# A change to a kernel

A Trainium2 kernel in Tile for eight cores. Each change is traced through the code before it is run; then its result is given, and at the end why.

## The inputs

From the reference program:

~~~python
D_MODEL = 2048
BATCH = 1
SEQ = 256
DEPTH = 1
CTX_LEN = 256
GRID_W = 64
RW_HEAD = 64
RW_WIDTH = D_MODEL // 2
RW_HEADS = RW_WIDTH // RW_HEAD
DECAY_LORA = 64
AAA_LORA = 64
CONV_W = 3
GN_EPS = 64e-5
MLA_HEADS = 8
QK_NOPE = 128
QK_ROPE = 64
QK_DIM = QK_NOPE + QK_ROPE
V_HEAD = 128
MLA_WIDTH = MLA_HEADS * V_HEAD
Q_LORA = 512
KV_LORA = 256
ROPE_BASE = 10000.0
Q_BLOCK = 128
EPS = 1e-6
IN_WIDTHS = (3 * RW_WIDTH,
             RW_WIDTH,
             2 * DECAY_LORA,
             2 * AAA_LORA,
             Q_LORA,
             KV_LORA,
             QK_ROPE,
             MLA_WIDTH,
             2 * D_MODEL)
IN_WIDTH = sum(IN_WIDTHS)
kernel_name = "hybrid_rwkv7_mla_prefix_dit_block"
f32 = jnp.float32
_drawn_inputs = setup_float32
def setup_float32(seed: int = 0) -> dict:
    key = jax.random.key(0)
    ks = iter(jax.random.split(key, 32))
    nrm = lambda shape, s: jax.random.normal(next(ks), shape, f32) * s
    D = D_MODEL
    conv_centre = jnp.array([0.0, 1.0, 0.0], f32)[None, :, None]
    return {
        "x": nrm((BATCH, SEQ, D), 1.0),
        "c": nrm((BATCH, D), 1.0),
        "ctx": nrm((BATCH, CTX_LEN, D), 1.0),
        "c_ctx": nrm((D,), 1.0),
        "norm_w": 1.0 + nrm((DEPTH, D), 0.05),
        "w_mod": nrm((DEPTH, D, 3 * D), 0.5 * D ** -0.5),
        "b_mod": nrm((DEPTH, 3 * D), 0.01),
        "w_in": nrm((DEPTH, D, IN_WIDTH), D ** -0.5),
        "conv_rkv": conv_centre + nrm((DEPTH, CONV_W, 3 * RW_WIDTH), 0.2),
        "w0": jax.random.uniform(next(ks), (DEPTH, 2, RW_WIDTH), f32, -4.0, 1.0),
        "w_decay_up": nrm((DEPTH, 2, DECAY_LORA, RW_WIDTH), 0.1 * DECAY_LORA ** -0.5),
        "a0": nrm((DEPTH, 2, RW_WIDTH), 0.5),
        "w_a_up": nrm((DEPTH, 2, AAA_LORA, RW_WIDTH), 0.5 * AAA_LORA ** -0.5),
        "k_k": 0.85 + nrm((DEPTH, RW_WIDTH), 0.05),
        "k_a": 1.0 + nrm((DEPTH, RW_WIDTH), 0.05),
        "r_k": nrm((DEPTH, RW_HEADS, RW_HEAD), 0.1),
        "ln_x_w": 1.0 + nrm((DEPTH, RW_WIDTH), 0.05),
        "ln_x_b": nrm((DEPTH, RW_WIDTH), 0.01),
        "q_norm_w": 1.0 + nrm((DEPTH, Q_LORA), 0.05),
        "w_uq": nrm((DEPTH, Q_LORA, MLA_HEADS * QK_DIM), Q_LORA ** -0.5),
        "kv_norm_w": 1.0 + nrm((DEPTH, KV_LORA), 0.05),
        "w_ukv": nrm((DEPTH, KV_LORA, MLA_HEADS * (QK_NOPE + V_HEAD)), KV_LORA ** -0.5),
        "q_gain": 1.0 + nrm((DEPTH, QK_DIM), 0.05),
        "k_gain": 1.0 + nrm((DEPTH, QK_DIM), 0.05),
        "w_branch_rwkv": nrm((DEPTH, RW_WIDTH, D), RW_WIDTH ** -0.5),
        "w_branch_mla": nrm((DEPTH, MLA_WIDTH, D), MLA_WIDTH ** -0.5),
        "w_out": nrm((DEPTH, D, D), D ** -0.5),
    }
def setup_float32(seed=0):
    import zlib
    import numpy as np
    out = dict(_drawn_inputs(seed))
    spreads = {}
    factors = {'c_ctx': 2.721,
     'norm_w': 3.056,
     'b_mod': 6.903,
     'w_decay_up': 64.0,
     'k_k': 200.0,
     'k_a': 5.99,
     'ln_x_w': 189.801,
     'ln_x_b': 200.0,
     'q_norm_w': 33.243,
     'w_uq': 6.361,
     'kv_norm_w': 34.882,
     'q_gain': 34.015,
     'k_gain': 34.458}
    for name, (base, spread) in spreads.items():
        noise = np.random.default_rng([zlib.crc32(name.encode()), seed]).standard_normal(out[name].shape)
        drawn = base * np.exp(spread * noise) if base else spread * noise
        out[name] = __import__('jax').numpy.asarray(drawn.astype(out[name].dtype))
    for name, factor in factors.items():
        out[name] = (out[name] * factor).astype(out[name].dtype)
    return out
def setup_inputs():
    return {k: jnp.asarray(v).astype(jnp.bfloat16) for k, v in setup_float32(0).items()}
~~~

## The kernel

This version passes the check below. Parts that the changes do not touch are left out, as marked.

~~~python
import numpy as np
import ml_dtypes
import concourse.bass as bass
import concourse.tile as tile
from concourse import mybir
ALL = ("core_a", "core_b", "hbm")
DUMP = None
def input_shard_spec():
    return {
        "w0": (None, None, ALL),
        "w_decay_up": (None, None, None, ALL),
        "a0": (None, None, ALL),
# ... lines 13 to 24 left out
def _consts():
    i = np.arange(128)
    same = (i[:, None] // 32) == (i[None, :] // 32)
# ... lines 28 to 37 left out
    bf = np.concatenate([c.astype(np.float32) for c in cols], 1).astype(ml_dtypes.bfloat16)
# ... lines 39 to 53 left out
    rope = np.stack([cos, sin], 1).reshape(2, 128, 2, 64).transpose(1, 0, 2, 3)
    return bf, masks.reshape(128, -1), f32c, np.ascontiguousarray(rope).astype(np.float32).reshape(128, -1)
def kernel(tc, ins, outs):
    nc = tc.nc
    bf = mybir.dt.bfloat16
# ... lines 59 to 61 left out
    OP = mybir.AluOpType
    V, A, G, T = nc.vector, nc.scalar, nc.gpsimd, nc.tensor
    SP = nc.sync
    GROUPS = [list(range(8))]
    pid = nc.partition_id()
    cb_np, cm_np, cf_np, rope_np = _consts()
    def dump(ap, name):
        if DUMP is not None:
            DUMP(tc, ap, name)
    def rsqrt(pool, out, v, n, name, iters=2, eng=None):
# ... lines 72 to 86 left out
    def broadcast(dst, src, stream):
        with tc.collective(replica_groups=GROUPS, shared_outs=[dst], sems=1, stream=stream) as cc:
            (recv,) = cc.sems
            inc = cc.remote_dma_broadcast_einops(dst, src, remote_sem=recv, repeat="R p f -> S p R f")
            cc.wait_inc(recv, inc, acquire=[dst])
    def after(inst, other, sync=True):
        tc.add_manual_dep(
            inst.ins, other.ins.name,
            mybir.DependencyInfo(
                mybir.DependencyClass.Sync if sync else mybir.DependencyClass.NoSync, mybir.DependencyReason.DATA
            ),
            reason="order",
        )
    cpool = tc.tile_pool(name="const", bufs=1)
    wpool = tc.tile_pool(name="wts", bufs=1)
    mpool = tc.tile_pool(name="main", bufs=1)
# ... lines 103 to 105 left out
    with cpool as cp, wpool as wp, mpool as mp, pspool as pp, manual:
        def ps(shape, dt=f32, tag="rw"):
            return pp.tile(shape, dt, tag=tag, bufs={"rw": 2, "rd": 2, "pj": 2, "ml": 2}[tag], name=tag)
        w_in = ins["w_in"][0].rearrange("(kt p) n -> p kt n", p=128)
        w_mod = ins["w_mod"][0].rearrange("(kt p) n -> p kt n", p=128)
        bm = ins["b_mod"][0]
        rowsA = mp.tile([32, 128], bf, name="rowsA")
        A.dma_start(out=rowsA[0:16, :], in_=ins["c"][0].rearrange("(r f) -> r f", f=128))
        A.dma_start(out=rowsA[16:32, :], in_=ins["c_ctx"][:].rearrange("(r f) -> r f", f=128))
        cb = cp.tile([128, cb_np.shape[1]], bf, name="cb")
        cbt = nc.inline_tensor(cb_np, name="cbt")
        A.dma_start(out=cb[:], in_=cbt[:, :])
        cf = cp.tile([128, 128], f32, name="cf")
        A.dma_start(out=cf[:], in_=nc.inline_tensor(cf_np, name="cft")[:, :])
# ... lines 120 to 130 left out
        for b in range(4):
            src = ins["x"][0] if b < 2 else ins["ctx"][0]
# ... lines 133 to 145 left out
        G.dma_start(out=rowsN[9:25, :], in_=ins["norm_w"][0].rearrange("(r f) -> r f", f=128))
# ... lines 147 to 154 left out
        G.dma_start(out=rows8[2:6, :], in_=ins["q_norm_w"][0].rearrange("(r f) -> r f", f=128))
        G.dma_start(out=rows8[6:8, :], in_=ins["kv_norm_w"][0].rearrange("(r f) -> r f", f=128))
        G.dma_start(out=oneh[:], in_=cbt[0:8, bass.ds(pid, 1)])
# ... lines 158 to 160 left out
        epsg = cp.tile([128, 1], f32, name="epsg")
# ... lines 162 to 168 left out
        SP.dma_start(out=rowsB[0:1, :], in_=ins["k_k"][:, :])
        SP.dma_start(out=rowsB[1:2, :], in_=ins["k_a"][:, :])
        SP.dma_start(out=rowsB[2:3, :], in_=ins["r_k"][0].rearrange("h n -> (h n)").unsqueeze(0))
        SP.dma_start(out=rowsB[3:4, :], in_=ins["ln_x_w"][:, :])
        SP.dma_start(out=rowsB[4:5, :], in_=ins["ln_x_b"][:, :])
        SP.dma_start(out=rowsB[5:7, :], in_=ins["a0"][0])
        SP.dma_start(out=w0row[0:1, :, :], in_=ins["w0"][:, :, :])
        def wload(name, n, off, step, gate=None, tag=None, parts=2, free=0):
            t = wp.tile([128, 16, n], bf, name=name, tag=tag or name)
            m = 16 // parts
            for hf in range(parts):
                i = SP.dma_start(
                    out=t[:, m * hf:m * hf + m, :],
                    in_=w_in[:, m * hf:m * hf + m, bass.ds(pid * step + off, n)] if step
                    else w_in[:, m * hf:m * hf + m, off:off + n],
                )
                if gate is not None and hf >= free:
                    after(i, gate)
            return t
        pr = ps([128, 32], bf, "ml")
# ... lines 189 to 211 left out
            prb = ps([128, 256], f32, "ml")
# ... lines 213 to 223 left out
                pt = ps([128, 8, 128], bf, ("rw", "rd", "pj", "rw")[b])
# ... lines 225 to 239 left out
        pmod = ps([128, 4, 2], f32, "ml")
# ... lines 241 to 251 left out
        def warm(n):
            pwarm = ps([128, 512], f32, "ml")
# ... lines 254 to 268 left out
        prn = ps([128, 29], bf, "rd")
# ... lines 270 to 274 left out
        dconv = wp.tile([128, 9, 128], bf, name="dconv")
        modmm(3)
        modv = mp.tile([128, 8], f32, name="modv")
        lastm = V.tensor_tensor(
            modv[:].rearrange("p (j c) -> p j c", c=2), pmod[:],
            colN[:, 25:29].unsqueeze(2).to_broadcast([128, 4, 2]), OP.add,
# ... lines 281 to 283 left out
        pr2 = ps([128, 7], bf, "ml")
        T.transpose(pr2[:], rowsB[:], cb[0:7, 0:7])
        psc = ps([128, 1], f32, "ml")
# ... lines 287 to 293 left out
        for j in range(9):
            A.activation(dconv[:, j, :], ident, AF.Copy, scale=colN[:, j:j + 1])
        w_lo = wload("w_lo", 128, 4096, 128, lastm, parts=4, free=2)
        w_k = wload("w_k", 128, 1024, 128, lastm)
# ... lines 298 to 303 stand in the diff
        kk_c, ka_c, rk_c, lnw_c, lnb_c = [colB[:, i:i + 1] for i in range(5)]
        mav = modA[:].rearrange("p r (j c) -> p r j c", c=2)
        g1 = mp.tile([128, 2, 16], f32, name="g1")
        sh = mp.tile([128, 2, 16], f32, name="sh")
        for c in range(2):
            V.scalar_tensor_tensor(
                g1[:, c, :].rearrange("p (r b) -> p r b", b=2), mav[:, :, 2:4, c], 1.0,
                colN[:, 9:25].rearrange("p (r b) -> p r b", b=2), OP.add, OP.mult,
            )
            V.tensor_copy(sh[:, c, :].rearrange("p (r b) -> p r b", b=2), mav[:, :, 0:2, c])
        def modulate(c, kts=range(16)):
            for kt in kts:
# ... lines 316 to 318 left out
                if e == "A":
                    A.activation(h, hi, AF.Identity, bias=sh[:, c, kt:kt + 1], scale=g1[:, c, kt:kt + 1])
                else:
                    nlast["md" if e == "G" else "mv"] = (G if e == "G" else V).tensor_scalar(
                        h, hi, g1[:, c, kt:kt + 1], sh[:, c, kt:kt + 1], OP.mult, OP.add
# ... lines 324 to 330 left out
        pl = ps([128, 512], f32, "rw")
        puk = ps([128, 512], f32, "rd")
# ... lines 333 to 341 left out
        late = tc.tile_pool(name="late", bufs=1, reuse_waits="tile")
        lp = late.__enter__()
        lastlo = V.tensor_scalar(lo[:, 256:512], pl[:, 256:512], scol[:], None, OP.mult)
# ... lines 345 to 351 left out
        after(G.memset(DTb[:], 0.0), lastlo)
        for d in range(2):
            after(G.tensor_copy(D[:, d], Ipk.unsqueeze(1).to_broadcast([128, 8, 32])), lastlo)
        strict = cp.tile([128, 2, 128], bf, name="strict")
        incl = cp.tile([128, 2, 128], bf, name="incl")
        after(G.tensor_copy(strict[:, 0, :], LT), lastlo)
        after(G.tensor_copy(strict[:, 1, :], GT), lastlo)
        after(G.tensor_copy(incl[:, 0, :], LE), lastlo)
        after(G.tensor_copy(incl[:, 1, :], GE), lastlo)
        losq = lp.tile([128, 512], bf, name="losq")
        A.copy(ub_k[:, 0, 2:258], puk[:, 0:256])
        A.activation(losq[:], pl[:], AF.Square)
        proj(puk, w_k, 1)
        plss = ps([128, 4], f32, "ml")
        for b in range(4):
            T.matmul(plss[:, b:b + 1], losq[:, b * 128:b * 128 + 128], ONES, start=True, stop=True)
        lss = mp.tile([128, 4], f32, name="lss")
# ... lines 369 to 375 stand in the diff
        ), lastls)
        wuq = wp.tile([128, 4, 192], bf, name="wuq")
        wukv = wp.tile([128, 2, 256], bf, name="wukv")
        after(SP.dma_start(out=wuq[:], in_=ins["w_uq"][0].rearrange("(kt p) n -> p kt n", p=128)), lastls)
        after(SP.dma_start(out=wukv[:], in_=ins["w_ukv"][0].rearrange("(kt p) n -> p kt n", p=128)), lastls)
        w_kr = wload("w_kr", 64, 5120, 0, lastls)
        w_r = wload("w_r", 128, 0, 128, lastls)
        gains = mp.tile([128, 2, 192], bf, name="gains")
        after(SP.dma_start(out=gains[:, 0, :], in_=ins["q_gain"][0].partition_broadcast(128)), lastls)
        after(SP.dma_start(out=gains[:, 1, :], in_=ins["k_gain"][0].partition_broadcast(128)), lastls)
        rope = cp.tile([128, 2, 2, 64], f32, name="rope")
        after(SP.dma_start(
            out=rope[:].rearrange("p a b c -> p (a b c)"), in_=nc.inline_tensor(rope_np, name="ropet")[:, :]
        ), lastls)
# ... lines 390 to 406 stand in the diff
        ), lastls)
        a0h = mp.tile([128, 2], f32, name="a0h")
        G.tensor_scalar(a0h[:], colB[:, 5:7], 0.5, None, OP.mult)
        kah = mp.tile([128, 2], f32, name="kah")
        G.tensor_scalar(kah[:, 0:1], ka_c, 0.5, None, OP.mult)
        G.tensor_scalar(kah[:, 1:2], ka_c, -0.5, 1.0, OP.mult, OP.add)
# ... lines 413 to 427 left out
        puv = ps([128, 512], f32, "pj")
        pws = []
        def warm2(n):
            pwarm = ps([128, 512], f32, "pj")
            for _ in range(n):
                T.matmul(pwarm[:], ident, hT[:, 0, :], start=True, stop=True)
        def mk_pw(hb):
            pw = ps([128, 2, 256], f32, "ml" if hb else "rw")
# ... lines 436 to 442 left out
            thw = lp.tile([128, 512], f32, tag="thw", bufs=2, name="thw")
            A.activation(thw[:], pw[:].rearrange("p a c -> p (a c)"), AF.Tanh, scale=0.5)
            pws.append(thw)
        def mk_lw(hb):
            V.tensor_scalar(
                lw[:, 2 * hb:2 * hb + 2].rearrange("p a b c -> p (a b c)"), pws[hb][:], cst, cst, OP.mult, OP.add
            )
        A.activation(twd[:, 0:256], loA[:, 0, 0:256], AF.Tanh)
        A.copy(ub_k[:, 1, 2:258], puk[:, 256:512])
# ... lines 452 to 455 left out
            pa = ps([128, 2, 256], f32, "rd")
# ... lines 457 to 467 left out
        pss = ps([128, 8], f32, "ml")
# ... lines 469 to 477 left out
        bet = lp.tile([128, 2, 512], bf, name="bet", tag="bet")
        KK = lp.tile([128, 2, 512], bf, name="KK", tag="KK")
        bh = lp.tile([128, 2, 512], bf, name="bh")
        Kh = lp.tile([128, 2, 512], bf, name="Kh")
# ... lines 482 to 487 left out
        qraw = lp.tile([128, 2, 192], f32, name="qraw", tag="qraw")
        kvraw = lp.tile([128, 4, 256], f32, name="kvraw", tag="kvraw")
        krr = lp.tile([128, 4, 64], f32, name="krr")
# ... lines 491 to 493 left out
        st = {}
        def f_q(b):
            def run():
                if b == 0:
                    st["q"] = ps([128, 2, 192], f32, "pj")
                for i in range(4):
                    T.matmul(
                        st["q"][:, b, :], loA[:, 2 + i, b * 128:b * 128 + 128], wuq[:, i, :],
                        start=i == 0, stop=i == 3,
                    )
                if b == 1:
                    A.copy(qraw[:], st["q"][:])
            return run
        def f_kv(b):
            def run():
                if b % 2 == 0:
                    st["kv"] = ps([128, 2, 256], f32, "pj")
                for i in range(2):
                    T.matmul(
                        st["kv"][:, b % 2, :], loA[:, 6 + i, b * 128:b * 128 + 128],
                        wukv[:, i, :], start=i == 0, stop=i == 1,
                    )
                if b % 2:
                    A.copy(kvraw[:, b - 1:b + 1, :], st["kv"][:])
            return run
        def f_kr(b):
            def run():
                if b == 0:
                    st["kr"] = ps([128, 4, 64], f32, "ml")
                for kt in range(16):
                    T.matmul(
                        st["kr"][:, b, :], hT[:, kt, b * 128:b * 128 + 128], w_kr[:, kt, :],
                        start=kt == 0, stop=kt == 15,
                    )
                if b == 3:
                    A.copy(krr[:], st["kr"][:])
            return run
        vq = mp.tile([128, 6], f32, name="vq")
        rq = mp.tile([128, 6], f32, name="rq")
        vk = mp.tile([128, 4], f32, name="vk")
        rk2 = mp.tile([128, 8], f32, name="rk2")
        def f_lsum():
# ... lines 536 to 538 left out
            V.tensor_tensor(lsum[:, 2:6], lssA[:, 6, :], lssA[:, 7, :], OP.add)
        def f_sqa(*idx):
            def run():
                for i in idx:
                    if i < 2:
                        A.activation(scr[:], qraw[:, i, :], AF.Square, accum_out=sq[:, i:i + 1])
                    elif i < 6:
                        A.activation(scr[:, 0:128], kvraw[:, i - 2, 0:128], AF.Square, accum_out=sq[:, i:i + 1])
                    else:
                        A.activation(scr[:, 0:64], krr[:, i - 6, :], AF.Square, accum_out=sq[:, i:i + 1])
            return run
        def f_rq():
            V.tensor_scalar(vq[:, 0:2], lsum[:, 0:2], 1e-6 / 512, 1e-12, OP.mult, OP.add)
            V.scalar_tensor_tensor(vq[:, 0:2], sq[:, 0:2], 1.0 / 192, vq[:, 0:2], OP.mult, OP.add)
            V.tensor_scalar(vq[:, 2:6], lsum[:, 2:6], 1.0 / 256, 1e-6, OP.mult, OP.add)
            rsqrt(mp, rq[:], vq[:], 6, "rq", eng=G)
        def f_vk():
            G.tensor_tensor(vk[:], rq[:, 2:6], rq[:, 2:6], OP.mult)
# ... lines 557 to 562 stand in the diff
            pc = ps([128, 512], f32, ("rw", "rd", "ml")[i])
            for b in range(4):
                T.matmul(pc[:, b * 128:b * 128 + 128], lw[:, b, d, :], allm[d][i], start=True, stop=True)
            keep[d][0].append(pc)
        for d in range(2):
            E1 = lp.tile([128, 512], bf, tag="E1", bufs=2, name="E1")
            E2 = lp.tile([128, 256], bf, tag="E2", bufs=2, name="E2")
            E3 = lp.tile([128, 512], bf, tag="E3", bufs=2, name="E3")
            E4 = lp.tile([128, 512], bf, tag="E4", bufs=2, name="E4")
            bn = lp.tile([128, 512], bf, tag="bn", bufs=2, name="bn")
            km = lp.tile([128, 512], bf, tag="km", bufs=2, name="km")
            na = lp.tile([128, 512], bf, tag="na", bufs=2, name="na")
            fm = lp.tile([128, 512], bf, tag="fm", bufs=2, name="fm")
            V.tensor_scalar(na[:], thas[d][:], -0.5, -0.5, OP.mult, OP.add)
            keep.append(([], E2, E4, bn, km, fm, E3, E1, na))
        proj(puv, w_v, 0, range(0, 6))
        cum(0, 0)
        cum(0, 1)
        pkb = ps([128, 512], f32, "ml")
# ... lines 582 to 592 left out
        proj(puv, w_v, 0, range(6, 16))
        for d in range(2):
            pcs, E2, E4, bn, km, fm, E3, E1, na = keep[d]
            A.activation(E1[:], pcs[0][:], AF.Exp)
            A.activation(E3[:], pcs[1][:], AF.Exp, scale=-1.0)
            V.tensor_tensor(bn[:], na[:], kkn[:], OP.mult)
            V.tensor_tensor(kap[:, d, :], kkn[:], E1[:], OP.mult)
            V.tensor_tensor(bet[:, d, :], bn[:], E3[:], OP.mult)
# ... lines 601 to 611 left out
        for d in range(2):
            pcs, E2, E4, bn, km, fm, E3 = keep[d][:7]
# ... lines 614 to 617 left out
        bht = lp.tile([128, 8, 128], bf, name="bht", tag="thw", bufs=2)
        Kht = lp.tile([128, 8, 128], bf, name="Kht", tag="kap2")
# ... lines 620 to 622 left out
        Bb = lp.tile([128, 2, 4, 128], bf, name="Bb", tag="lw")
        Bk = lp.tile([128, 2, 4, 128], bf, name="Bk", tag="thw", bufs=2)
# ... lines 625 to 627 left out
        def tposes(src, tag="rw"):
# ... lines 629 to 656 left out
            px = ps([128, 8, 32], f32, "rd")
# ... lines 658 to 669 left out
            px = ps([128, 8, 32], f32, "rd")
# ... lines 671 to 673 left out
        fills = []
        pur = ps([128, 512], f32, "pj")
        def f_r(part):
            return lambda: proj(pur, w_r, 0, range(4 * part, 4 * part + 4))
        def fill(n=1):
            for _ in range(n):
                if fills:
                    fills.pop(0)()
# ... lines 682 to 685 left out
            ptv = ps([128, 4, 128], bf, "rw")
# ... lines 687 to 692 left out
            def run():
                pak = ps([128, 8, 64], f32, "rw")
                for s in range(8):
                    T.matmul(
                        pak[:, s, :], AkT[:, h, s, :], Vt[:, s // 2, 64 * h:64 * h + 64], start=True, stop=True
                    )
                A.copy(Rt[:, h, :, 64:128], pak[:])
            return run
        pmask = []
        def f_seq(*fs):
            def run():
                for f in fs:
                    f()
            return run
# ... lines 707 to 733 left out
            def run():
                st_tp[name] = tposes(src, tag)
# ... lines 736 to 740 left out
            def run():
                V.tensor_tensor(bh[:, d, :], keep[d][3][:], keep[d][2][:], OP.mult)
# ... lines 743 to 771 left out
        def pe_ak(h, half):
            def run():
                pm = ps([128, 2, 2, 128], f32, "rw")
                for b2 in range(2):
                    b = 2 * half + b2
                    for d in range(2):
                        T.matmul(
                            pm[:, b2, d, :], KK[64 * h:64 * h + 64, d, b * 128:b * 128 + 128],
                            kap[64 * h:64 * h + 64, d, b * 128:b * 128 + 128], start=True, stop=True,
                        )
                st["ak", h, half] = pm
            return run
        def ev_ak(h, half):
            def run():
                dv = AkT[:, h, 4 * half:4 * half + 4, :].rearrange("p (b d) c -> p b d c", d=2)
                mk = strict[:].unsqueeze(1).to_broadcast([128, 2, 2, 128])
                A.copy(dv, st["ak", h, half][:])
                pmask.append(G.tensor_tensor(dv, dv, mk, OP.mult))
            return run
        def pe_vt():
            st["vt"] = ps([128, 4, 128], bf, "rw")
            for b in range(4):
                T.transpose(st["vt"][:, b, :], vT[:, b * 128:b * 128 + 128], ident)
        def ev_vt():
            A.copy(Vt[:], st["vt"][:])
        def pe_pak(h):
            def run():
                st["pak"] = ps([128, 8, 64], f32, "rw")
                for s in range(8):
                    T.matmul(
                        st["pak"][:, s, :], AkT[:, h, s, :], Vt[:, s // 2, 64 * h:64 * h + 64],
                        start=True, stop=True,
                    )
            return run
        def ev_pak(h):
            return lambda: A.copy(Rt[:, h, :, 64:128], st["pak"][:])
        def pe_tp(name, src):
            def run():
                st[name] = tposes(src, "rw")
# ... lines 811 to 816 stand in the diff
                    zs[name] = ps([128, 512], f32, "pj")
                proj(zs[name], w, 0, range(2 * part, 2 * part + 2))
                if part == 7:
                    pz = zs[name][:, 0:256]
                    th = lp.tile([128, 256], bf, name=name + "_th")
                    A.activation(th[:], pz, AF.Tanh, scale=0.5)
                    G.tensor_scalar(th[:], th[:], 0.5, 0.5, OP.mult, OP.add)
                    z = lp.tile([128, 256], bf, name=name + "_z")
                    V.tensor_tensor(z[:], th[:], pz, OP.mult)
                    zs[name] = z
# ... lines 827 to 841 stand in the diff
        def st_dta(h):
            V.transpose(DT[:, h].rearrange("p s c -> p (s c)"), D[:, h].rearrange("p s c -> p (s c)"))
        def st_dtb(h):
# ... lines 845 to 866 left out
            sb[1]()
        st_dta(0)
        st_pred(1, 4)
# ... lines 870 to 877 stand in the diff
                for s4 in range(4):
# ... lines 879 to 885 stand in the diff
            pm = ps([128, 4, 64], f32, tag)
            r = slice(32 * q, 32 * q + 32)
            for h in range(2):
                hh = slice(64 * h, 64 * h + 64)
                for s4 in range(4):
                    s = 4 * half + s4
                    T.matmul(
                        pm[hh, s4, :], TR[r, h, s, 0:64], bht[r, s, hh], start=True, stop=True,
                        tile_position=(32 * q, 64 * h),
                    )
            V.tensor_tensor(
                Mt[:, q, 4 * half:4 * half + 4], pm[:], Pd[q][:, 4 * half:4 * half + 4], OP.add
            )
        def pe_b(q, half, tag):
            pb = ps([128, 4, 64], f32, tag)
            r = slice(32 * q, 32 * q + 32)
            for h in range(2):
                hh = slice(64 * h, 64 * h + 64)
                for s4 in range(4):
                    s = 4 * half + s4
                    T.matmul(
                        pb[hh, s4, :], Kht[r, s, hh], Vt[r, s // 2, hh], start=True, stop=False,
                        tile_position=(32 * q, 64 * h),
                    )
                    T.matmul(
                        pb[hh, s4, :], bht[r, s, hh], TR[r, h, s, 64:128], start=False, stop=True,
# ... lines 912 to 926 stand in the diff
        rkt = lp.tile([128, 256], bf, name="rkt")
        prod = lp.tile([128, 256], bf, name="prod")
        G.tensor_tensor(kms[:, 0, :], keep[0][4][:, 0:256], keep[1][4][:, 0:256], OP.add)
# ... lines 930 to 932 left out
        def f_b(dst, lhs, h):
            return lambda: amat(dst, lhs, rho, h, 0, incl, "pj")
        def f_qt():
            pq = ps([128, 4, 128], f32, "pj")
            for s in range(4):
                for h in range(2):
                    hh = slice(64 * h, 64 * h + 64)
                    T.matmul(pq[hh, s, :], TR[:, h, s, 0:64], Bb[:, h, s, :], start=True, stop=True)
            V.tensor_tensor(
                QT[:].rearrange("p (b d) t -> p b d t", d=2), pq[:].rearrange("p (b d) t -> p b d t", d=2),
                rho[:].rearrange("p d (b t) -> p b d t", t=128), OP.add,
            )
        py = []
        def f_intra(h):
            def run():
                py.append(ps([128, 256], f32, "rw"))
                hh = slice(64 * h, 64 * h + 64)
                for b in range(2):
                    for d in range(2):
                        s = 2 * b + d
                        o = py[h][hh, b * 128:b * 128 + 128]
# ... lines 954 to 960 stand in the diff
                    zs[name] = ps([128, 512], f32, "pj")
                proj(zs[name], w, 0, range(4 * part, 4 * part + 4))
                if part == 3:
                    pz = zs[name][:, 0:256]
                    th = lp.tile([128, 256], bf, name=name + "_th")
                    A.activation(th[:], pz, AF.Tanh, scale=0.5)
                    V.tensor_scalar(th[:], th[:], 0.5, 0.5, OP.mult, OP.add)
                    z = lp.tile([128, 256], bf, name=name + "_z")
                    V.tensor_tensor(z[:], th[:], pz, OP.mult)
                    zs[name] = z
            return run
        Hc = lp.tile([128, 256], f32, name="Hc", tag="fm", bufs=2)
        Gc = lp.tile([128, 256], f32, name="Gc", tag="fm", bufs=2)
        def f_hc():
            pcf = ps([128, 256], f32, "pj")
            T.matmul(pcf[:], HB, prod[:], start=True, stop=True)
# ... lines 977 to 1024 stand in the diff
                if n == 4:
                    G.memset(kx4[:, :, 3, 64:128], 0.0)
                A.copy(x4[:, :, 0, :], src[:, :, 0:128])
                G.tensor_tensor(x4[:, :, 1, :], src[:, :, 0:128], x4[:, :, 0, :], OP.subtract)
                A.copy(x4[:, :, 2, 0:64], src[:, :, 128:192])
                lo_dst = x4[:, :, 2, 64:128] if n == 2 else x4[:, :, 3, 0:64]
                V.tensor_tensor(lo_dst, src[:, :, 128:192], x4[:, :, 2, 0:64], OP.subtract)
                if n == 4:
                    V.tensor_copy(kx4[:, :, 2, 64:128], kx4[:, :, 2, 0:64])
            return run
        def f_tq():
            ptq = ps([128, 6, 128], bf, "ml")
            for i in range(6):
                T.transpose(ptq[:, i, :], qx[:, i // 3, i % 3, :], ident)
            V.tensor_copy(qT4[:].rearrange("p a b c -> p (a b) c"), ptq[:])
        def f_tk(hb):
            def run():
                ptk4 = ps([128, 2, 4, 128], bf, "ml")
                for b2 in range(2):
                    for i in range(4):
                        T.transpose(ptk4[:, b2, i, :], kx4[:, 2 * hb + b2, i, :], ident)
                (A.copy if hb else V.tensor_copy)(
                    kT4[:].rearrange("p i b t -> p b i t")[:, 2 * hb:2 * hb + 2], ptk4[:]
                )
            return run
        scale = 192.0 ** -0.5
        att = {}
        def f_sc(b, part):
            prs = ((0, 0), (0, 1), (1, 0), (2, 2), (2, 3))
            def run():
                if part == 0:
                    att[b] = ps([128, 512], f32, "ml")
                for j in ((0, 1), (2, 3), (4,))[part]:
                    qi, ki = prs[j]
                    T.matmul(
                        att[b][:], qT4[:, b, qi, :], kT4[:, ki].rearrange("p b t -> p (b t)"),
                        start=j == 0, stop=j == 4,
                    )
                if part == 2:
                    mx = mp.tile([128, 1], f32, tag="mx", bufs=2, name="mx")
                    V.reduce_max(mx[:], att[b][:], axis=mybir.AxisListType.X)
                    V.tensor_scalar(mx[:], mx[:], -scale, None, OP.mult)
                    att["mx", b] = mx
            return run
        def f_sm(b):
            def run():
                P = lp.tile([128, 512], bf, tag="E3", bufs=2, name="P")
                sm = mp.tile([128, 1], f32, tag="sm", bufs=2, name="sm")
                A.activation(P[:], att[b][:], AF.Exp, bias=att["mx", b][:], scale=scale, accum_out=sm[:])
                V.reciprocal(sm[:], sm[:])
                V.tensor_scalar(P[:], P[:], sm[:], None, OP.mult)
                att["P", b] = P
            return run
        def f_pt(b):
            def run():
                ptp = ps([128, 4, 128], bf, "ml")
                for j in range(4):
                    T.transpose(ptp[:, j, :], att["P", b][:, j * 128:j * 128 + 128], ident)
                V.tensor_copy(PT[:, :, b * 128:b * 128 + 128], ptp[:])
            return run
        o_m = lp.tile([128, 256], bf, name="o_m")
        omA = mp.tile([128, 8, 256], bf, name="omA", tag="omA")
        def f_om():
            pom = ps([128, 256], f32, "ml")
            for j in range(4):
                T.matmul(pom[:], vt2[:, j, :], PT[:, j, :], start=j == 0, stop=j == 3)
            V.tensor_tensor(o_m[:], pom[:], zs["zm"][:], OP.mult)
            broadcast(omA[:], o_m[:], "oml")
        gates = lp.tile([128, 4, 256], bf, name="gates", tag="KK")
        pgs = {}
        def f_g(j, part):
            w = w_gr if j < 2 else w_gm
            def run():
                if part == 0:
                    pgs[j] = ps([128, 256], f32, "pj")
                for kt in range(4 * part, 4 * part + 4):
                    T.matmul(
                        pgs[j][:], w[:, kt, (j % 2) * 128:(j % 2) * 128 + 128], hT[:, kt, 0:256],
                        start=kt == 0, stop=kt == 15,
                    )
                if part == 3:
                    A.activation(gates[:, j, :], pgs[j][:], AF.Tanh, scale=0.5)
                    V.tensor_scalar(gates[:, j, :], gates[:, j, :], 0.5, 0.5, OP.mult, OP.add)
            return run
        gx = mp.tile([128, 256], f32, name="gx")
        def f_gx():
            pgm = ps([128, 256], f32, "pj")
            for kt in range(16):
                T.matmul(
                    pgm[:], sc[:, kt, 0:1].to_broadcast([128, 128]), wg[:, kt, :], start=kt == 0, stop=kt == 15
                )
            V.tensor_tensor(gx[:], pgm[:], gb[:], OP.add)
        def f_bp(dst, lhs, h):
            return lambda: amat(dst, lhs, rho, h, 0, incl, "pj", True)
        def f_gg(j, part):
            w = w_gr if j < 2 else w_gm
            def run():
                if part == 0:
                    pgs[j] = ps([128, 256], f32, "pj")
                for kt in range(2 * part, 2 * part + 2):
                    T.matmul(
                        pgs[j][:], w[:, kt, (j % 2) * 128:(j % 2) * 128 + 128], hT[:, kt, 0:256],
                        start=kt == 0, stop=kt == 15,
                    )
                if part == 7:
                    A.activation(gates[:, j, :], pgs[j][:], AF.Tanh, scale=0.5)
                    V.tensor_scalar(gates[:, j, :], gates[:, j, :], 0.5, 0.5, OP.mult, OP.add)
            return run
        def f_mx(q, tag):
            return lambda: pe_m(q, 0, tag)
        def f_bx(q, tag):
# ... lines 1136 to 1156 stand in the diff
            [(b, q) for b in (3, 2, 1, 0) for q in (3, 2, 1, 0)],
        ]
        Bf = Bh[:].rearrange("p q s c -> p (q s) c")
        def bidx(d, k):
# ... lines 1161 to 1177 left out
        for k in range(1, 15):
            for h in range(2):
                hh = slice(64 * h, 64 * h + 64)
                pz = ps([128, 2, 64], f32, "rd")
# ... lines 1182 to 1192 left out
                if h == 0:
                    V.tensor_tensor(Z[hh, k + 1], pz[hh], bsl, OP.add)
                else:
                    A.copy(Z[hh, k + 1], pz[hh])
            for f in sa.get(k, []):
                f()
            for kk in inters.get(k, []):
                inter(kk, 0)
# ... lines 1201 to 1213 stand in the diff
        V.tensor_tensor(yc[:], pyc[:], Gc[:], OP.mult)
# ... lines 1215 to 1225 stand in the diff
                pnb[:, b * 128:b * 128 + 128], rnb[:, 2 * b:2 * b + 2, :].rearrange("p a c -> p (a c)"), ident,
                start=True, stop=True,
            )
# ... lines 1229 to 1235 stand in the diff
        mm = lp.tile([128, 2, 256], f32, name="mm", tag="bet")
        for j in range(2):
            pb = ps([128, 256], f32, "pj")
            for k in range(8):
# ... lines 1240 to 1242 left out
        for b in range(2):
            ts = slice(128 * b, 128 * b + 128)
            mg = lp.tile([128, 2, 128], bf, name="mg", tag="kT" if b else "ksq")
            for j in range(2):
                pb = ps([128, 128], f32, "pj")
                for k in range(8):
                    T.matmul(pb[:], wbr[:, k, j * 128:j * 128 + 128], orA[:, k, ts], start=k == 0, stop=k == 7)
                t = lp.tile([128, 128], f32, tag="bn", bufs=2, name="mr")
                V.tensor_tensor(t[:], pb[:], gates[:, j, ts], OP.mult)
                V.tensor_tensor(mg[:, j, :], t[:], mm[:, j, ts], OP.add)
# ... lines 1253 to 1259 stand in the diff
            pf = ps([128, 256], f32, "rw")
            for k in range(16):
                T.matmul(
# ... lines 1263 to 1265 left out
            t = lp.tile([128, 256], f32, tag="fm", bufs=2, name="mf")
            fin = lp.tile([128, 256], bf, name="fin", tag="kx" if b else "twd")
            V.tensor_tensor(t[:], pf[:], gx[:], OP.mult)
            V.tensor_tensor(fin[:], t[:], xres[:, b, :], OP.add)
            finA = mp.tile([128, 8, 256], bf, name=f"finA{b}", tag="loA" if b else "orA")
            broadcast(finA[:], fin[:], f"fin{b}")
            SP.dma_start(
# ... lines 1273 to 1275 left out
~~~

## The check

Each version is built for the chip and then run in the instruction-level simulator with its race detector on. The run must end, and the outputs must be finite and agree with the reference within bounds. A version can fail by a data race, a semaphore race, a deadlock, NaN or inf, wrong values, a read of memory that it has not written, or a refusal by the build. The simulator fills memory that was never written with NaN and refuses most reads of bytes that still belong to an earlier tile. Tile gives a tile its slot at its first write; tiles of one tag take their slots in the order in which the code first writes them, while other ready work may be reordered; a deadlock over slots is found when the kernel is built. The race detector takes semaphore waits and drains, with what follows from them, as order. Queue order serves between TensorE's matmuls and transposes, except in the row-tile case below; on another engine it does not order a compute instruction's write after an earlier compute instruction's read, whatever the distance. It also counts as data races, when nothing orders them, two engines on one PSUM bank and 32-partition quadrant, reads included; two matmuls from different row tiles of one tiling mode into one bank and quadrant; and two Pool instructions in which different Q7 cores both read or both write the same 16 partitions, the cores being counted from each operand's start partition. A wait on an engine's compute instruction covers its earlier compute instructions. Most reads of SBUF or PSUM bytes last written under another tensor's name are refused, padding included.

## Change 1, to the kernel above

~~~diff
--- before.py
+++ after.py
@@ -298,6 +298,7 @@
         for d in range(2):
             after(SP.dma_start(out=wdu[64 * d:64 * d + 64, d, :], in_=ins["w_decay_up"][0, d]), lastm)
             after(SP.dma_start(out=wau[64 * d:64 * d + 64, d, :], in_=ins["w_a_up"][0, d]), lastm)
+        w_v = wload("w_v", 128, 2048, 128, lastm)
         hT = mp.tile([128, 16, 512], bf, name="hT", tag="hT")
         warm(10)
         xevac(2, 1, rsb1)
@@ -369,7 +370,6 @@
         lssA = mp.tile([128, 8, 4], f32, name="lssA")
         lastls = V.tensor_copy(lss[:], plss[:])
         broadcast(lssA[:], lss[:], "lss")
-        w_v = wload("w_v", 128, 2048, 128, lastlo)
         cm = cp.tile([128, 5, 2, 32], mybir.dt.uint8, name="cm")
         after(SP.dma_start(
             out=cm[:].rearrange("p a b c -> p (a b c)"), in_=nc.inline_tensor(cm_np, name="cmt")[:, :]
@@ -390,17 +390,17 @@
         w_zr = wload("w_zr", 128, 3072, 128, lastls)
         gb = mp.tile([128, 256], bf, name="gb")
         after(SP.dma_start(out=gb[:], in_=bm[bass.ds(pid * 256 + 4096, 256)].partition_broadcast(128)), lastls)
-        w_zm = wload("w_zm", 128, 5184, 128, lastls, tag="w_v")
+        w_zm = wload("w_zm", 128, 5184, 128, lastls)
         w_gm = wload("w_gm", 256, 8256, 256, lastls)
         w_gr = wload("w_gr", 256, 6208, 256, lastls)
+        wg = wp.tile([128, 16, 256], bf, name="wg")
+        after(SP.dma_start(out=wg[:], in_=w_mod[:, :, bass.ds(pid * 256 + 4096, 256)]), lastls)
         wbm = wp.tile([128, 8, 256], bf, name="wbm", tag="w_lo")
         after(SP.dma_start(out=wbm[:], in_=ins["w_branch_mla"][0].rearrange("(kt p) n -> p kt n", p=128)), lastls)
         wbr = wp.tile([128, 8, 256], bf, name="wbr", tag="w_k")
         after(SP.dma_start(out=wbr[:], in_=ins["w_branch_rwkv"][0].rearrange("(kt p) n -> p kt n", p=128)), lastls)
         wo = wp.tile([128, 16, 256], bf, name="wo")
         after(SP.dma_start(out=wo[:], in_=ins["w_out"][0].rearrange("(kt p) n -> p kt n", p=128)), lastls)
-        wg = wp.tile([128, 16, 256], bf, name="wg")
-        after(SP.dma_start(out=wg[:], in_=w_mod[:, :, bass.ds(pid * 256 + 4096, 256)]), lastls)
         xres = mp.tile([128, 2, 256], bf, name="xres")
         after(SP.dma_start(
             out=xres[:], in_=ins["x"][0].rearrange("(b p) n -> p b n", p=128)[:, :, bass.ds(pid * 256, 256)]
@@ -557,6 +557,50 @@
             G.tensor_tensor(vk[:], vk[:], sq[:, 2:6], OP.mult)
             G.tensor_tensor(vk[:], vk[:], sq[:, 6:10], OP.add)
             G.tensor_scalar(vk[:], vk[:], 1.0 / 192, 1e-6, OP.mult, OP.add)
+        qn = lp.tile([128, 2, 192], f32, name="qn")
+        kn = lp.tile([128, 4, 192], f32, name="kn")
+        vt2 = lp.tile([128, 4, 128], bf, name="vt2")
+        tmp = lp.tile([128, 2, 2, 64], f32, name="ropetmp", tag="E4", bufs=2)
+        tm2 = lp.tile([128, 2, 2, 64], f32, name="ropetm2", tag="E4", bufs=2)
+        qx = lp.tile([128, 2, 3, 128], bf, name="qx", tag="qraw")
+        kx4 = lp.tile([128, 4, 4, 128], bf, name="kx4", tag="kvraw")
+        qT4 = lp.tile([128, 2, 3, 128], bf, name="qT4")
+        kT4 = lp.tile([128, 4, 4, 128], bf, name="kT4")
+        PT = lp.tile([128, 4, 256], bf, name="PT")
+        def f_rk():
+            rsqrt(mp, rk2[:, 0:4], vk[:], 4, "rk2", eng=G)
+            G.tensor_tensor(rk2[:, 4:8], rk2[:, 0:4], rq[:, 2:6], OP.mult)
+        def f_qn():
+            for b in range(2):
+                V.scalar_tensor_tensor(
+                    qn[:, b, :], qraw[:, b, :], rq[:, b:b + 1], gains[:, 0, :], OP.mult, OP.mult
+                )
+        def f_kn1():
+            for b in range(4):
+                G.tensor_scalar(kn[:, b, 128:192], krr[:, b, :], rk2[:, b:b + 1], None, OP.mult)
+                G.tensor_tensor(kn[:, b, 128:192], kn[:, b, 128:192], gains[:, 1, 128:192], OP.mult)
+        def f_kn2(*bs):
+            def run():
+                for b in bs:
+                    V.scalar_tensor_tensor(
+                        kn[:, b, 0:128], kvraw[:, b, 0:128], rk2[:, 4 + b:5 + b], gains[:, 1, 0:128], OP.mult, OP.mult
+                    )
+            return run
+        def f_vt2():
+            for b in range(4):
+                A.activation(vt2[:, b, :], kvraw[:, b, 128:256], AF.Copy, scale=rq[:, 2 + b:3 + b])
+        def f_rope(i):
+            src = (qn, kn)[i]
+            def run():
+                rot = src[:, 0:2, 128:192]
+                rv = rot.rearrange("p b (a w f) -> p b a w f", a=2, w=2)
+                tv = tmp[:, i].rearrange("p b (a w f) -> p b a w f", a=2, w=2)
+                sv = rope[:, :, 1, :].rearrange("p b (a w f) -> p b a w f", a=2, w=2)
+                for w in range(2):
+                    G.tensor_tensor(tv[:, :, :, w, :], rv[:, :, :, 1 - w, :], sv[:, :, :, w, :], OP.mult)
+                G.tensor_tensor(tm2[:, i], rot, rope[:, :, 0, :], OP.mult)
+                G.tensor_tensor(rot, tm2[:, i], tmp[:, i], OP.add)
+            return run
         keep = []
         allm = ((LT, LE, GT), (GT, GE, LT))
         def cum(d, i):
@@ -811,6 +855,7 @@
             return run
         def nop():
             pass
+        zs = {}
         def f_zz(w, name, part):
             def run():
                 if part == 0:
@@ -827,15 +872,17 @@
             return run
         def zr2(i):
             return f_seq(f_zz(w_zr, "zr", 2 * i), f_zz(w_zr, "zr", 2 * i + 1))
+        def zr(i):
+            return f_zz(w_zr, "zr", i)
         slots = [
             (f_seq(pe_ak(0, 0), pe_ak(0, 1)), f_seq(ev_ak(0, 0), ev_ak(0, 1))),
             (f_vconv, f_vT),
-            (f_seq(pe_ak(1, 0), pe_ak(1, 1)), f_seq(ev_ak(1, 0), ev_ak(1, 1))),
+            (f_seq(pe_ak(1, 0), pe_ak(1, 1), zr(0)), f_seq(ev_ak(1, 0), ev_ak(1, 1))),
             (f_seq(pe_vt, f_kr(0)), ev_vt),
-            (f_seq(f_kr(1), f_r(0)), f_sqa(2, 3)),
-            (f_seq(pe_tp("bht", bh), f_kr(2)), lambda: A.copy(bht[:], st["bht"][:])),
-            (f_seq(pe_pak(0), f_kr(3)), ev_pak(0)),
-            (f_seq(pe_pak(1), pe_tp("kht", Kh)), f_seq(ev_pak(1), lambda: A.copy(Kht[:], st["kht"][:]))),
+            (f_seq(f_kr(1), zr(1)), f_sqa(2, 3)),
+            (f_seq(pe_tp("bht", bh), f_kr(2), zr(2)), lambda: A.copy(bht[:], st["bht"][:])),
+            (f_seq(pe_pak(0), f_kr(3), zr(3)), f_seq(ev_pak(0), f_sqa(6, 7))),
+            (f_seq(pe_pak(1), pe_tp("kht", Kh), zr(4)), f_seq(ev_pak(1), lambda: A.copy(Kht[:], st["kht"][:]))),
         ]
         def st_x(h):
             A.copy(X[:, h], pxs[h][:])
@@ -870,8 +917,11 @@
         st_dtb(0)
         st_dta(1)
         st_dtb(1)
-        f_r(1)()
-        f_sqa(4, 5, 6, 7)()
+        zr(5)()
+        f_r(0)()
+        f_sqa(4, 5, 8, 9)()
+        f_vk()
+        f_rk()
         for h in range(2):
             for half in range(2):
                 ptr = ps([128, 4, 128], f32, "rd" if h else "rw")
@@ -879,7 +929,9 @@
                     s = 4 * half + s4
                     T.matmul(ptr[:, s4, :], DTb[:, h, s, :], Rt[:, h, s, :], start=True, stop=True)
                 (V.tensor_copy if half == 0 else A.copy)(TR[:, h, 4 * half:4 * half + 4, :], ptr[:])
-        f_r(2)()
+        f_qn()
+        f_r(1)()
+        f_rope(0)()
         Mt = lp.tile([128, 4, 8, 64], bf, name="Mt", tag="NT")
         Bh = lp.tile([128, 4, 8, 64], bf, name="Bh", tag="AkT")
         def pe_m(q, half, tag):
@@ -912,15 +964,16 @@
                         tile_position=(32 * q, 64 * h),
                     )
             A.copy(Bh[:, q, 4 * half:4 * half + 4], pb[:])
-        for q, tag in ((0, "rd"), (3, "rd"), (1, "pj"), (2, "rw")):
+        for q, tag in ((0, "rw"), (3, "rw"), (1, "ml"), (2, "rd")):
             pe_b(q, 1, tag)
-        for q, tag in ((1, "ml"), (2, "ml"), (0, "rw"), (3, "rd")):
+        f_r(2)()
+        for q, tag in ((1, "ml"), (2, "rd"), (0, "rw"), (3, "rw")):
             pe_m(q, 1, tag)
         f_r(3)()
         f_rc()
-        f_sqa(8, 9)()
-        f_vk()
+        zr(6)()
         f_rconv()
+        zr(7)()
         f_rT()
         for d in range(2):
             G.tensor_tensor(rho[:, d, :], rT[:], keep[d][1][:], OP.mult)
@@ -954,7 +1007,6 @@
                         T.matmul(o, Vt[:, b, hh], Bk[:, h, s, :], start=d == 0 and b == 0, stop=False)
                         T.matmul(o, TR[:, h, s, 64:128], Bb[:, h, s, :], start=False, stop=False)
             return run
-        zs = {}
         def f_z(w, name, part):
             def run():
                 if part == 0:
@@ -977,48 +1029,6 @@
             V.tensor_tensor(Hc[:], pcf[:], vT[:, 0:256], OP.mult)
             V.scalar_tensor_tensor(Hc[:], Hc[:], lnb_c, zs["zr"][:], OP.add, OP.mult)
             V.tensor_scalar(Gc[:], zs["zr"][:], lnw_c, None, OP.mult)
-        qn = lp.tile([128, 2, 192], f32, name="qn")
-        kn = lp.tile([128, 4, 192], f32, name="kn")
-        vt2 = lp.tile([128, 4, 128], bf, name="vt2")
-        tmp = lp.tile([128, 2, 2, 64], f32, name="ropetmp", tag="E4", bufs=2)
-        tm2 = lp.tile([128, 2, 2, 64], f32, name="ropetm2", tag="E4", bufs=2)
-        qx = lp.tile([128, 2, 3, 128], bf, name="qx", tag="qraw")
-        kx4 = lp.tile([128, 4, 4, 128], bf, name="kx4", tag="kvraw")
-        qT4 = lp.tile([128, 2, 3, 128], bf, name="qT4")
-        kT4 = lp.tile([128, 4, 4, 128], bf, name="kT4")
-        PT = lp.tile([128, 4, 256], bf, name="PT")
-        def f_rk():
-            rsqrt(mp, rk2[:, 0:4], vk[:], 4, "rk2", eng=G)
-            G.tensor_tensor(rk2[:, 4:8], rk2[:, 0:4], rq[:, 2:6], OP.mult)
-        def f_qn():
-            for b in range(2):
-                V.scalar_tensor_tensor(
-                    qn[:, b, :], qraw[:, b, :], rq[:, b:b + 1], gains[:, 0, :], OP.mult, OP.mult
-                )
-            for b in range(4):
-                A.activation(vt2[:, b, :], kvraw[:, b, 128:256], AF.Copy, scale=rq[:, 2 + b:3 + b])
-        def f_kn1():
-            for b in range(4):
-                V.scalar_tensor_tensor(
-                    kn[:, b, 128:192], krr[:, b, :], rk2[:, b:b + 1], gains[:, 1, 128:192], OP.mult, OP.mult
-                )
-        def f_kn2():
-            for b in range(4):
-                V.scalar_tensor_tensor(
-                    kn[:, b, 0:128], kvraw[:, b, 0:128], rk2[:, 4 + b:5 + b], gains[:, 1, 0:128], OP.mult, OP.mult
-                )
-        def f_rope(i):
-            src = (qn, kn)[i]
-            def run():
-                rot = src[:, 0:2, 128:192]
-                rv = rot.rearrange("p b (a w f) -> p b a w f", a=2, w=2)
-                tv = tmp[:, i].rearrange("p b (a w f) -> p b a w f", a=2, w=2)
-                sv = rope[:, :, 1, :].rearrange("p b (a w f) -> p b a w f", a=2, w=2)
-                for w in range(2):
-                    G.tensor_tensor(tv[:, :, :, w, :], rv[:, :, :, 1 - w, :], sv[:, :, :, w, :], OP.mult)
-                G.tensor_tensor(tm2[:, i], rot, rope[:, :, 0, :], OP.mult)
-                G.tensor_tensor(rot, tm2[:, i], tmp[:, i], OP.add)
-            return run
         def f_split(i):
             x4, src, n = ((qx, qn, 2), (kx4, kn, 4))[i]
             def run():
@@ -1136,21 +1146,16 @@
             return lambda: pe_b(q, 0, tag)
         def zm(i):
             return f_zz(w_zm, "zm", i)
-        def zr(i):
-            return f_zz(w_zr, "zr", i)
         sa = {
-            1: [f_mx(1, "ml"), f_bx(1, "pj")], 2: [f_mx(2, "ml"), f_bx(2, "pj")],
-            3: [f_mx(0, "ml"), f_bx(0, "pj"), f_rk], 4: [f_mx(3, "ml"), f_bx(3, "pj")],
-            5: [f_b(Bb, bet, 0), f_bp(Bk, KK, 0)], 6: [f_b(Bb, bet, 1), f_bp(Bk, KK, 1)],
-            7: [zr(0), f_qn], 8: [zr(1)], 9: [f_qt, f_kn1], 10: [f_intra(0), f_intra(1), f_kn2],
-            11: [zr(2), zr(3)], 12: [zr(4), zr(5)], 13: [zr(6)], 14: [zr(7)],
+            1: [f_kn2(0, 1), f_kn1, f_mx(1, "ml"), f_bx(1, "pj"), zm(0)], 2: [f_kn2(2, 3), f_mx(2, "ml"), f_bx(2, "pj"), zm(1)],
+            3: [f_mx(0, "ml"), f_bx(0, "pj"), zm(2), f_rope(1)], 4: [f_mx(3, "ml"), f_bx(3, "pj"), zm(3), f_split(0)],
+            5: [f_b(Bb, bet, 0), f_bp(Bk, KK, 0), zm(4)], 6: [f_b(Bb, bet, 1), f_bp(Bk, KK, 1), f_split(1)],
+            7: [zm(5), zm(6)], 8: [f_tq, zm(7)], 9: [f_qt, f_tk(0), f_vt2],
+            10: [f_intra(0), f_intra(1), f_tk(1), f_hc],
+            11: [f_sc(0, 0)], 12: [f_sc(0, 1), f_sc(0, 2)], 13: [f_sc(1, 0), f_sc(1, 1)], 14: [f_sc(1, 2), f_sm(0)],
         }
         inters = {11: [8, 9], 12: [10, 11], 13: [12, 13], 14: [14]}
-        fills += [f_hc, f_rope(0), f_rope(1), f_split(0), f_split(1)] + [zm(i) for i in range(8)]
-        fills += [f_tq, f_tk(0), f_tk(1)] + [f_gg(2, i) for i in range(8)]
-        fills += [f_sc(0, 0), f_sc(0, 1), f_sc(0, 2), f_sm(0), f_sc(1, 0), f_sc(1, 1), f_sc(1, 2), f_sm(1)]
-        fills += [f_gg(3, i) for i in range(8)] + [f_pt(0), f_pt(1), f_om]
-        fills += [f_gg(j, i) for j in (0, 1) for i in range(8)]
+        fills += [f_gg(j, i) for j in (2, 3, 0, 1) for i in range(8)] + [f_gx]
         Z = lp.tile([128, 16, 2, 64], bf, name="Z", tag="Rt")
         orders = [
             [(b, q) for b in (2, 3, 0, 1) for q in range(4)],
@@ -1201,13 +1206,15 @@
                 inter(kk, 1)
         inter(15, 0)
         inter(15, 1)
-        fill(1)
         yb = lp.tile([128, 256], bf, name="yb")
         V.tensor_copy(yb[0:64, :], py[0][0:64, :])
         A.copy(yb[64:128, :], py[1][64:128, :])
-        dump(yb[:], "y")
+        fill(2)
+        f_sm(1)()
         pyc = ps([128, 256], f32, "rw")
         T.matmul(pyc[:], HC, yb[:], start=True, stop=True)
+        f_pt(0)()
+        fill(2)
         ysq = lp.tile([128, 256], bf, name="ysq")
         A.activation(ysq[:], pyc[:], AF.Square)
         yc = lp.tile([128, 256], f32, name="yc", tag="E1", bufs=2)
@@ -1215,11 +1222,15 @@
         pvr = ps([128, 4], f32, "rd")
         for b in range(2):
             T.matmul(pvr[:, 2 * b:2 * b + 2], ysq[:, b * 128:b * 128 + 128], B264, start=True, stop=True)
+        f_pt(1)()
+        fill(3)
         sd = mp.tile([128, 4], f32, name="sd")
-        A.activation(sd[:], pvr[:], AF.Sqrt, bias=epsg[:])
-        V.reciprocal(sd[:], sd[:])
+        V.tensor_scalar(sd[:], pvr[:], 64e-5, None, OP.add)
+        rsqrt(mp, sd[:], sd[:], 4, "rgn")
         rnb = mp.tile([128, 4, 64], bf, name="rnb")
         V.tensor_copy(rnb[:], sd[:].unsqueeze(2).to_broadcast([128, 4, 64]))
+        f_om()
+        fill(2)
         pnb = ps([128, 256], f32, "rd")
         for b in range(2):
             T.matmul(
@@ -1229,7 +1240,6 @@
         V.tensor_tensor(yc[:], yc[:], pnb[:], OP.mult)
         o_r = lp.tile([128, 256], bf, name="o_r")
         V.tensor_tensor(o_r[:], yc[:], Hc[:], OP.add)
-        dump(o_r[:], "o_r")
         orA = mp.tile([128, 8, 256], bf, name="orA", tag="orA")
         broadcast(orA[:], o_r[:], "orw")
         fill(99)
@@ -1253,7 +1263,6 @@
             mgA = mp.tile([128, 8, 256], bf, name=f"mgA{b}", tag="hT" if b else "omA")
             broadcast(mgA[:], mg[:].rearrange("p a b -> p (a b)"), f"mrg{b}")
             mgs.append(mgA)
-        f_gx()
         for b in range(2):
             ts = slice(128 * b, 128 * b + 128)
             mgA = mgs[b]
~~~

### Trace

1. Hunks in order.
 - `w_v` loads earlier, gated on `lastm`.
 - `w_zm` loses `tag="w_v"`, and the `wg` load moves ahead of `wbm`.
 - The q/k tiles and helpers move up. `f_vt2` is split from `f_qn`, `f_kn1` goes to Pool, and `f_kn2` is split.
 - `zs` and `zr` are defined earlier, and zr parts enter `slots` (PSUM tag "pj").
 - `f_r`, `f_sqa`, `f_vk`, `f_rk`, `f_qn` and `f_rope(0)` shift. `pe_b`/`pe_m` tags change.
 - `sa` is rebuilt with zm, splits, transposes and scores, and `fills` is reduced to gates plus `f_gx`.
 - In the tail, `f_sm(1)`, `f_pt`, `f_om` and fills interleave, and Sqrt is replaced by `rsqrt`.

2. Weights. `w_zm` is 16*128*2 = 4096 bytes per partition in a slot of its own, and the old shared `w_v` slot stays. The pool totals cannot be formed from printed lines. The added tag removes a reuse wait, so no order is lost. `w_v`, `wg` and `w_zm` are each written by `SP.dma_start` under their own names before `proj(puv, w_v, ...)`, `f_gx` and `zm`.

3. PSUM "pj" (2 slots) before the scan. `puv` is evacuated to `ub_v` before the slots, and the V convolution's slot `(f_vconv, f_vT)` precedes `zr(0)`. Parts 0 to 7 hold one slot from `zr(0)` to `zr(7)`. `pur` gets its slot at its first write, now `f_r(0)` after `zr(5)`. Both slots are then held until `f_rc`. Does a third "pj" tile come in between? The TR loop uses "rd"/"rw". `pe_b` was `(1, "pj")` and is now `(1, "ml")`; `pe_m` uses "ml", "rd", "rw", "rw". None does. The bodies of `f_rc` and `f_rconv` are left out.

4. The zr parts: slot entries give 0, 1, 2, 3, 4, then 5, 6, 7. Part 0 allocates, and part 7 evacuates with A, then G on SBUF `th`, then V with `pz` from PSUM. Pool never touches PSUM. `proj` covers tiles 2p and 2p+1, so all 16 are covered once.

5. Row-tile writes: each `pe_b` or `pe_m` call uses one `q`, hence one row tile, and has its own bank. Calls reusing a "rw" bank wait for the `V.tensor_tensor` or `A.copy` evacuation. Different row tiles therefore never meet in one bank.

6. Statistics. `f_sqa(6, 7)` stands in the slot whose first half runs `f_kr(3)`, and that runs `A.copy(krr[:], ...)`. `ev_pak(0)` reads `st["pak"]` from the same first half, so the second half follows it. Before `f_vk`, indices 2, 3, 6, 7, 4, 5, 8, 9 are all written. No `f_rq` call is printed between the new and old places of `f_vk`; its call is left out and must stand earlier. `f_rk` follows `f_vk`.

7. Pool ops: `f_kn1` writes `kn[:, b, 128:192]` and multiplies in place, all from partition 0. Each Q7 core therefore meets only its own 16 partitions. A [P, 1] scalar operand and SBUF operands suit the engine. `f_kn2` writes columns 0:128, which are disjoint. `f_rope(1)` at k=3 follows `f_kn1` at k=1, and `f_split(1)` at k=6 follows both.

8. Shared tags. `tmp` and `tm2` (1024 bytes each) use "E4"; their `tile()` calls now precede the E4 calls. Slots are given at first writes, which still come in the order E4, E4, tmp, tm2. `bh` reads `keep[d][2]` before the slots stage; any later E4 reader would be unseen.

9. "kvraw" (one slot): `kx4` is first written by `G.memset(kx4[:, :, 3, 64:128], 0.0)` in `f_split(1)` at k=6. `f_kn2` reads `kvraw` at k=1 and 2, but `f_vt2` reads `kvraw[:, b, 128:256]` at k=9, later in the code. Does that make a cycle? The memset needs the release of `kvraw`, which needs the four `A.activation` calls. Those need only `kvraw`, `rq` and the private tile `vt2`, all available before k=1, and nothing of `kx4`. The dependency graph has no cycle. Only a schedule that kept ACT strictly in code order would put `A.copy(x4[:, :, 0, :], ...)` ahead of them and block. Other ready work may be reordered ahead of a write that awaits a slot, so the activations can go first. What the `manual` context imposes is left out. This stays the chief risk.

10. "qraw": `qx` is written at k=4. `f_qn` and the squares read `qraw` earlier in the code, which settles it.

11. "pj" in the scan. zm holds one slot from k=1 to k=8; `f_bx`, `f_b`, `f_bp` and `f_qt` take the other one at a time. Would fills inside the loop add a third? In the passing version the first fill was `f_hc`, which needs `zs["zr"]` finished by `zr(7)` at k=14, so the hidden loop lines call no fill. `f_hc` now runs at k=10, after `zr(7)` and `zm(7)`.

12. "ml" in the scan: `f_mx`, then `f_tq`, then two `f_tk`. `att[0]` is held from k=11 and `att[1]` from k=13. `f_sm(0)` at k=14 frees the first and `f_sm(1)` the second, before `f_pt(1)` needs its turn. The tile use of `inter` is left out; its results belong to `py`, which already has "rw".

13. `gates` takes the "KK" slot. It is first written by `f_gg(2, 7)` after the loop, while `f_bp(Bk, KK, ...)` reads at k=5 and 6. `P` takes "E3", whose readers are early. Fills number 33: 2 + 2 + 3 + 2 = 9 go before `orw` and `fill(99)` takes the rest, `f_gx` included. `gx` is therefore written before its use.

14. Tail. `f_om` needs `PT` from both `f_pt` calls, `vt2` and `zs["zm"]`; all precede it. `rsqrt(mp, sd[:], sd[:], 4, "rgn")` passes one tile as output and input. Whether its body, lines 72 to 86, writes `out` before the last read of `v` is left out; nothing printed shows a fault. `64e-5` matches GN_EPS. `oml` now precedes `orw` on every core alike, on separate streams.

15. Weighing. No certain fault appears on printed lines. The riskiest access is `f_vt2` reading `kvraw` after `kx4` claims its slot in code order. It is closed by the activations depending on `kvraw` and `rq` alone, which lets them be scheduled first. If order were strict, a deadlock at build would be met ahead of the `rsqrt` aliasing. The forecast is a pass, held with moderate confidence.

Verdict before the run: it passes the check (chance of passing: 57 in 100).

### Result

The version deadlocked.

~~~text
concourse.bass_interp.DeadlockException: Deadlock detected!
Tile mgA0_2200 (needed by I-2202, InstRemoteDMABroadcastHostgenTriggerAnt from kernel.py::88) is waiting for a slot of tag 'omA' of pool 'main' (bufs=1); all of that tag's slots are held by omA_1545.
Tile finA0_2258 (needed by I-2260, InstRemoteDMABroadcastHostgenTriggerAnt from kernel.py::88) is waiting for a slot of tag 'orA' of pool 'main' (bufs=1); all of that tag's slots are held by orA_2076.
Tile mgA1_2231 (needed by I-2233, InstRemoteDMABroadcastHostgenTriggerAnt from kernel.py::88) is waiting for a slot of tag 'hT' of pool 'main' (bufs=1); all of that tag's slots are held by hT_426.
Tile kx4_735 (needed by I-1778, InstMemset from kernel.py::1036) is waiting for a slot of tag 'kvraw' of pool 'late' (bufs=1); all of that tag's slots are held by kvraw_720.
If the tiles on a line above must be live at the same time, raise bufs= for their tag or give some of them another tag.
Core 0, ins I-1780, InstTensorTensor from kernel.py::1038 deadlocked waiting for instruction I-1779, InstTensorCopy from kernel.py::1037 to complete in instruction I-1780
Core 0, ins I-1781, InstTensorCopy from kernel.py::1039 deadlocked waiting for instruction I-1779, InstTensorCopy from kernel.py::1037 to start in instruction I-1781
Core 0, ins I-1782, InstTensorTensor from kernel.py::1041 deadlocked waiting for instruction I-1781, InstTensorCopy from kernel.py::1039 to complete in instruction I-1782
Core 0, ins I-1783, InstTensorCopy from kernel.py::1043 deadlocked waiting for instruction I-1781, InstTensorCopy from kernel.py::1039 to complete in instruction I-1783
Core 0, ins I-1783, InstTensorCopy from kernel.py::1043 deadlocked waiting for instruction I-1782, InstTensorTensor from kernel.py::1041 to start in instruction I-1783
Core 0, ins I-1787, InstTensorTensor from kernel.py::1199 deadlocked waiting for instruction I-1783, InstTensorCopy from kernel.py::1043 to start in instruction I-1787
[cut]
~~~

## Trying a fix

Step 9 named this access but wrongly ruled out a deadlock. The message has kx4_735, needed by memset I-1778 (line 1036), waiting for the one "kvraw" slot, held by kvraw_720. The memset is in `f_split(1)` at k=6 and awaits the release of `kvraw`. Its last readers are the four `A.activation` calls of `f_vt2`, which change 1 placed at k=9. On ACT they stand behind I-1779, the `A.copy` of line 1037, which also writes `kx4` and waits for the same slot. I-1781 waits for I-1779 "to start", so ACT keeps code order here and the ring closes. The omA, orA and hT waits lie later in the code; the message is cut. A repair must put `f_vt2` before k=6. At k=5 it follows `f_kn2`, whose `rk2` already needed `rq`. `qraw` shows no such late reader in print.

~~~diff
--- before.py
+++ after.py
@@ -1150,6 +1150,6 @@
             1: [f_kn2(0, 1), f_kn1, f_mx(1, "ml"), f_bx(1, "pj"), zm(0)], 2: [f_kn2(2, 3), f_mx(2, "ml"), f_bx(2, "pj"), zm(1)],
             3: [f_mx(0, "ml"), f_bx(0, "pj"), zm(2), f_rope(1)], 4: [f_mx(3, "ml"), f_bx(3, "pj"), zm(3), f_split(0)],
-            5: [f_b(Bb, bet, 0), f_bp(Bk, KK, 0), zm(4)], 6: [f_b(Bb, bet, 1), f_bp(Bk, KK, 1), f_split(1)],
-            7: [zm(5), zm(6)], 8: [f_tq, zm(7)], 9: [f_qt, f_tk(0), f_vt2],
+            5: [f_b(Bb, bet, 0), f_bp(Bk, KK, 0), zm(4), f_vt2], 6: [f_b(Bb, bet, 1), f_bp(Bk, KK, 1), f_split(1)],
+            7: [zm(5), zm(6)], 8: [f_tq, zm(7)], 9: [f_qt, f_tk(0)],
             10: [f_intra(0), f_intra(1), f_tk(1), f_hc],
             11: [f_sc(0, 0)], 12: [f_sc(0, 1), f_sc(0, 2)], 13: [f_sc(1, 0), f_sc(1, 1)], 14: [f_sc(1, 2), f_sm(0)],
~~~

At k=5 the four activations read `kvraw` and `rq`, both finished, and write the private `vt2`, so the slot is released before the memset of k=6 needs it. No tile, byte or PSUM bank is added. What the deadlock may have hidden is the tail: `rsqrt` is given `sd` as both output and input, and its body is left out. That aliasing and the hidden loop lines hold the chance down. Chance of passing: 85 in 100.

The patched version passed the check.

The pass confirms that placing `f_vt2` ahead of `f_split(1)` removes the deadlock; the patched version was not run on a chip. The patch cures the fault for the check and keeps the early split. It gives up only the later place of the `vt2` activations; the memset on Pool at k=6 still waits for them to finish. The printed part of the message does not name these activations: their place in the ring is read from the code, and the pass bears it out. The repair need not stand before k=6, as was said before the run: by the same rule a place inside k=6 ahead of `f_split(1)` should serve, as should the end of k=2 after `f_kn2(2, 3)`. Neither was run.

## Why change 1 failed

The deciding rule, from the case and the tries' message: a slot's successor cannot be written until the old tile's last reader is done, and leave to reorder ready work need not bring a later reader forward. Before the change, the `vt2` activations stood in `f_qn` at k=7, and the split came later from `fills`, so code order kept every reader of `kvraw` ahead of `kx4`.

On a chip. The build stops while the instructions are being ordered, so no program exists and nothing reaches a chip.

The trace in hindsight. Step 9 found the pair, then closed it with "The dependency graph has no cycle" and "the activations can go first", taking permission to reorder as a guarantee that it would be done. Step 15 repeated this when it called the access closed.

The diff offered a warning: it took the `vt2` activations out of `f_qn` and set them after the split, with ACT instructions both in the split and in the late reader. Comparing the old and new order of that pair would have turned the forecast.

Step 10 is sound for `qx`. Step 14 only raised the aliasing in `rsqrt`; the patched version keeps that call and passes, so it is no fault under this check.

To carry over. When a change moves the first write of a tile that reuses a one-slot tag, list every reader of the old tile in code order. A reader left after that write closes a ring if its engine keeps it behind work that waits for that write, directly or through other engines, even where the data dependencies alone form no cycle. That other ready work may be reordered is no ground for ruling the ring out.
